# A change to a kernel

A Trainium2 kernel in Tile. Each change is traced through the code before it is run; then its result is given, and at the end why.

## The inputs

From the reference program:

~~~python
D_MODEL = 1024
BATCH = 1
SEQ = 1024
DEPTH = 2
N_MIXERS = 2
N_A = (DEPTH + N_MIXERS - 1) // N_MIXERS
N_B = DEPTH // N_MIXERS
RWKV_HEAD = 64
RWKV_HEADS = D_MODEL // RWKV_HEAD
D_DECAY_LORA = max(32, int(round(1.8 * D_MODEL ** 0.5 / 32)) * 32)
D_AAA_LORA = max(32, int(round(1.8 * D_MODEL ** 0.5 / 32)) * 32)
D_MV_LORA = max(32, int(round(1.3 * D_MODEL ** 0.5 / 32)) * 32)
D_GATE_LORA = max(32, int(round(0.6 * D_MODEL ** 0.8 / 32)) * 32)
GN_EPS = RWKV_HEAD * 1e-5
ATT_HEADS = 16
ATT_HEAD_DIM = D_MODEL // ATT_HEADS
KV_LATENT = 128
IDX_HEADS = 8
IDX_DIM = 64
TOPK_MAX = 256
TOPK_DIV = 4
Q_BLOCK = 128
DSA_PROJ = ATT_HEADS * ATT_HEAD_DIM + KV_LATENT + IDX_HEADS * IDX_DIM + IDX_DIM + IDX_HEADS
REL_BUCKETS = 32
REL_MAX_DIST = 128
FFN_HIDDEN = -(-8 * D_MODEL // (3 * 256)) * 256
DEEPNORM_ALPHA = (2 * DEPTH) ** 0.25
DEEPNORM_BETA = (8 * DEPTH) ** -0.25
LN_EPS = 1e-5
kernel_name = 'hybrid_rwkv7_dsa_deepnorm_adaln'
~~~

The reference program's inputs, by name, type and shape:

~~~text
x: float32 [1, 1024, 1024]
c: float32 [1, 1024]
ada_w: float32 [2, 1024, 6144]
ada_b: float32 [2, 6144]
ln_g: float32 [2, 2, 1024]
ln_b: float32 [2, 2, 1024]
ffn_w_in: float32 [2, 1024, 5632]
ffn_w_out: float32 [2, 2816, 1024]
rwkv_mu: float32 [1, 6, 1024]
rwkv_w_rkv: float32 [1, 3, 1024, 1024]
rwkv_w0: float32 [1, 1024]
rwkv_w1: float32 [1, 1024, 64]
rwkv_w2: float32 [1, 64, 1024]
rwkv_a0: float32 [1, 1024]
rwkv_a1: float32 [1, 1024, 64]
rwkv_a2: float32 [1, 64, 1024]
rwkv_v0: float32 [0, 1024]
rwkv_v1: float32 [0, 1024, 32]
rwkv_v2: float32 [0, 32, 1024]
rwkv_g1: float32 [1, 1024, 160]
rwkv_g2: float32 [1, 160, 1024]
rwkv_k_k: float32 [1, 1024]
rwkv_k_a: float32 [1, 1024]
rwkv_r_k: float32 [1, 16, 64]
rwkv_lnx_g: float32 [1, 1024]
rwkv_lnx_b: float32 [1, 1024]
rwkv_w_out: float32 [1, 1024, 1024]
dsa_w_in: float32 [1, 1024, 1736]
dsa_kv_norm: float32 [1, 128]
dsa_w_uk: float32 [1, 16, 64, 128]
dsa_w_uv: float32 [1, 16, 128, 64]
dsa_w_out: float32 [1, 1024, 1024]
rel_bias: float32 [32, 16]
~~~

## The kernel

This version passes the check below. Parts that the changes do not touch are left out, as marked.

~~~python
import math
from contextlib import ExitStack
import numpy as np
import concourse.bass as bass
import concourse.tile as tile
from concourse import mybir
from concourse._compat import with_exitstack
F32 = mybir.dt.float32
F32R = mybir.dt.float32r
BF16 = mybir.dt.bfloat16
I32 = mybir.dt.int32
I16 = mybir.dt.int16
AF = mybir.ActivationFunctionType
OP = mybir.AluOpType
AX = mybir.AxisListType
PSUM = bass.MemoryType.PSUM
P = 128
T = 1024
D = 1024
KT = D // P
HN = 512
NTT = HN // P
FH = 2816
FT = FH // P
KAPPA = math.exp(-0.5)
ALPHA = 4.0 ** 0.25
LN_EPS = 1e-5
GN_EPS = 64e-5
# ... lines 29 to 32 left out
C_ID, C_CEN, C_SEL, C_M, C_M64, C_RST, C_CS, C_CN, C_E4 = 0, 128, 256, 512, 768, 832, 896, 1024, 1152
C_ALL = 1153
def constants():
# ... lines 36 to 39 left out
    for ft in range(KT):
# ... lines 41 to 52 left out
    oh = np.zeros((32, 384), np.float32)
    for i in range(384):
        n = 255 - i
        if 0 <= n <= 127:
            if n < 16:
                bk = n
            else:
                bk = min(31, 16 + int(np.float32(np.log(np.float32(n / 16.0))) / math.log(8.0) * 16))
            oh[bk, i] += 1.0
            oh[31, i] -= 1.0
    return a, oh
def dap(ap, off, dims):
    return bass.AP(tensor=ap.tensor, offset=ap.offset + off, ap=[list(d) for d in dims])
@with_exitstack
# ... lines 67 to 74 stand in the diff
    cur = []
    def banks(st, name, **bufs):
        cur.append((pool(st, name, space=PSUM), bufs))
        st.callback(cur.pop)
# ... lines 79 to 84 stand in the diff
    V = nc.vector
    A = nc.scalar
    G = nc.gpsimd
    dma = nc.sync.dma_start
    def act(o, i, f=AF.Identity, **kw):
        return A.activation(o, i, f, **kw)
    lastv = [None]
    def sub(eng, lo, x, hi):
        i = eng.tensor_tensor(lo, x, hi.bitcast(F32), op=OP.subtract)
        if eng is V:
            lastv[0] = i
    def hilo(hi, lo, x, eng=G):
        V.tensor_scalar(hi, x, 1.0, None, op0=OP.mult)
        sub(eng, lo, x, hi)
    def gmul(o, x, y):
        G.tensor_tensor(o, x, y, op=OP.mult)
    cst = cp.tile([P, C_ALL], F32, name="cst")
    dma(cst, a["cst"])
    ident = cst[:, C_ID:C_ID + P]
# ... lines 104 to 106 left out
    modf = cp.tile([P, 2, 48], F32, name="modf")
# ... lines 108 to 112 left out
        r2 = p0.tile([P, P], F32, name="r2")
# ... lines 114 to 127 left out
        pt = pst()
# ... lines 129 to 133 left out
        csr = cp.tile([P, 8, 32], F32, name="csr")
        V.tensor_copy(csr, pt[:, 264:272, None].to_broadcast([P, 8, 32]))
    mu = vf[:, 0:48]
    w0, a0, kkv, kav, rkv, lxg, lxb = (vf[:, 48 + 8 * i:56 + 8 * i] for i in range(7))
    lng = lambda l, s: vf[:, NV1 + (2 * l + s) * 8:NV1 + (2 * l + s) * 8 + 8]
    lnb = lambda l, s: vf[:, NV1 + 32 + (2 * l + s) * 8:NV1 + 40 + (2 * l + s) * 8]
    adb = [vf[:, NV1 + 64:NV1 + 112], vf[:, NV1 + 112:NV1 + 160]]
# ... lines 141 to 144 left out
    ones = cp.tile([P, 1], F32, name="ones")
    V.memset(ones, 1.0)
    mhalf = cp.tile([P, 8], F32, name="mhalf")
    V.memset(mhalf, -0.5)
    low = [V, V, G]
    def wst():
        return wp.tile([P, 1024], F32, tag="wst", bufs=3, name="wst")
    def split(st, n=1024, step=512):
        hi, lo = [], []
        for c in range(0, n, step):
            m = min(step, n - c)
            h_ = wp.tile([P, 512], F32R, tag="whi", bufs=6, name="whi")
            l_ = wp.tile([P, 512], F32R, tag="wlo", bufs=6, name="wlo")
            A.copy(h_[:, :m], st[:, c:c + m])
            sub(low[0], l_[:, :m], st[:, c:c + m], h_[:, :m])
            low.append(low.pop(0))
            hi.append(h_)
            lo.append(l_)
        return hi, lo
    def wcols(w, off, ld, ncol=P):
        st = wst()
        dma(st[:, :KT * ncol].rearrange("p (k n) -> p k n", n=ncol), dap(w, off, [[ld, P], [P * ld, KT], [1, ncol]]))
        kp = 512 // ncol
        hi, lo = split(st, KT * ncol, kp * ncol)
        v = lambda t: [t[k // kp][:, k % kp * ncol:k % kp * ncol + ncol] for k in range(KT)]
        return v(hi), v(lo)
    def wrows(w, k0, nk, col, ld):
        st = wst()
        dma(st[:, :nk * 512].rearrange("p (k n) -> p k n", n=512),
            dap(w, k0 * P * ld + col, [[ld, P], [P * ld, nk], [1, 512]]))
        hi, lo = split(st, nk * 512)
        return hi, lo
    def mm3(o, lh, ll, rh, rl, first, last):
        mm(o, lh, rh, start=first, stop=False)
        mm(o, lh, rl, start=False, stop=False)
        mm(o, ll, rh, start=False, stop=last)
    bank = ["g"]
    def proj_fm(w, off, ld, xhi, xlo, ncol=P, c=slice(0, 512)):
        wh, wl = wcols(w, off, ld, ncol)
        o = psx(bank[0])
        for k in range(KT):
# ... lines 186 to 194 stand in the diff
                    dap(a["ada_w"], l * D * 6 * D + 2 * k2 * P * 6 * D + j * 512, [[6 * D, P], [P * 6 * D, 2], [1, 512]]))
                for i in range(2):
                    k = 2 * k2 + i
                    q = 32 * (k % 4)
                    mm(o[q:q + 32, :], csr[:, k, :], st[:, i * 512:i * 512 + 512], start=k < 4, stop=k >= 4,
                       skip_group_check=True)
                if k2 < 3:
# ... lines 202 to 204 left out
            mp = pst()
# ... lines 206 to 209 left out
    def take(gen, n=1000):
        for _ in range(n):
            if next(gen, gen) is gen:
                return
    es = [slice(0, 64), slice(64, 128)]
    def weave(ga, na, gb, nb):
        ia = ib = 0
        while ga or gb:
            if ga and (not gb or ia * nb <= ib * na):
                ia += 1
                ga = None if next(ga, ga) is ga else ga
# ... lines 221 to 242 stand in the diff
        r = tmp()[:48, :P]
        V.tensor_copy(r, pt[:48, :P])
        dma(modd[l], r)
    hsc = cp.tile([P, 4, 8], F32, name="hsc")
    hbi = cp.tile([P, 4, 8], F32, name="hbi")
    def hin_vec(l, s):
        i = 2 * l + s
        sh = modf[:, l, 24 * s:24 * s + 8]
        sc = modf[:, l, 24 * s + 8:24 * s + 16]
        if i == 0:
            V.tensor_scalar(hsc[:, 0, :], sc, 1.0, None, op0=OP.add)
            V.tensor_copy(hbi[:, 0, :], sh)
        else:
            pl, p_s = (i - 1) // 2, (i - 1) % 2
            V.scalar_tensor_tensor(hsc[:, i, :], sc, 1.0, lng(pl, p_s), op0=OP.add, op1=OP.mult)
            V.scalar_tensor_tensor(hbi[:, i, :], sc, 1.0, lnb(pl, p_s), op0=OP.add, op1=OP.mult)
            V.tensor_tensor(hbi[:, i, :], hbi[:, i, :], sh, op=OP.add)
# ... lines 260 to 262 left out
        st = wst()
# ... lines 264 to 270 left out
    with ExitStack() as st:
        ta = pool(st, "ada0")
        take(ada(0, 0, 4, lambda: ta.tile([P, D], F32, tag="ast", bufs=12, name="ast"),
                 lambda: ta.tile([P, 512], F32, tag="pm", bufs=2, name="pm")))
    hin_vec(0, 0)
    zd = [[tc.dram_tile([HN, D], F32, name=f"z{i}_{h}") for h in range(2)] for i in range(3)]
    bkd = [tc.dram_tile([P, KT, 2, HN], F32, name=f"bkd{h}") for h in range(2)]
    vad = [tc.dram_tile([P, 3, KT, HN], F32, name=f"var{h}") for h in range(2)]
    nsd = [tc.dram_tile([KT, P, HN], F32, name=f"nsd{h}") for h in range(2)]
    tsd = [tc.dram_tile([128, 64, 64], F32, name=f"tsd{h}") for h in range(2)]
    t1d = [tc.dram_tile([128, 32, 32], F32, name=f"t1d{h}") for h in range(2)]
    sgd = [tc.dram_tile([160, HN], F32, name=f"sgd{h}") for h in range(2)]
# ... lines 283 to 290 stand in the diff
    def head_rows_out(rows, dst):
        for q in range(4):
            for r in range(2):
                dma(dst[2 * q + 8 * r:2 * q + 8 * r + 2, :], rows[32 * q + 2 * r:32 * q + 2 * r + 2, :])
# ... lines 295 to 297 left out
    def ptile(p1, tag="tmp", bufs=7):
# ... lines 299 to 308 left out
        for ft in range(KT):
# ... lines 310 to 313 left out
        for tt in range(NTT):
# ... lines 315 to 342 left out
        for ft in range(KT):
# ... lines 344 to 354 left out
        for src, r0, n in ((pg, 0, 128), (pg2, 128, 32)):
# ... lines 356 to 364 left out
        tmp = lambda tag="tmp", bufs=7: ptile(p1, tag, bufs)
# ... lines 366 to 403 left out
        xh, xl = mix2(1)
        low_rank_out()
        kt = []
        ss = psu()
        for ft in range(KT):
# ... lines 409 to 417 left out
        xh, xl = mix2(2)
# ... lines 419 to 421 left out
        r64 = p1.tile([P, 64], F32, tag="r64", name="r64")
        flat = lambda t: t.rearrange("a (b c) -> (a b) c", c=64)
# ... lines 424 to 428 left out
        for ft in range(KT):
# ... lines 430 to 464 left out
        xh, xl = mix2(0)
        ss = psu()
        for ft in range(KT):
# ... lines 468 to 482 left out
    def tinv_dve(hf, tp):
        for b in range(2):
            n_ = tp.tile([P, 32, 32], F32, tag="tn", name="tn")
            x_ = tp.tile([P, 32, 32], F32, tag="tx", name="tx")
# ... lines 487 to 490 left out
            for s in range(31):
                m = 31 - s
                t_ = tp.tile([P, 256], F32, tag="tt", bufs=1, name="tt")
                tv = t_[:, :m * (s + 1)].rearrange("p (t j) -> p t j", j=s + 1)
                V.tensor_tensor(tv, n_[:, s + 1:32, s, None].to_broadcast([P, m, s + 1]),
                                x_[:, s, None, 0:s + 1].to_broadcast([P, m, s + 1]), op=OP.mult)
                V.tensor_tensor(x_[:, s + 1:32, 0:s + 1], x_[:, s + 1:32, 0:s + 1], tv, op=OP.add)
                yield
            if b == 0:
                dma(t1d[hf], x_)
            xt = tp.tile([P, 32, 32], F32, tag="tn", name="tn")
# ... lines 502 to 508 stand in the diff
            uq = g * 32 + q * 8
            dma(n1[qs[q]], dap(nsd[hf], (uq % 16 * 64 + 32) * HN + uq // 16 * 64, [[HN, 32], [64 * HN, 8], [1, 32]]))
            dma(t1[qs[q]], dap(t1d[hf], uq * 1024, [[32, 32], [1024, 8], [1, 32]]))
# ... lines 512 to 522 stand in the diff
    with ExitStack() as st:
        zp = pool(st, "zp")
        zz = zp.tile([P, 1024], F32, name="zz")
        V.memset(zz, 0.0)
        for hf in range(2):
            dma(dap(tsd[hf], 32 * 64, [[4096, P], [64, 32], [1, 32]]), zz.rearrange("p (a b) -> p a b", b=32))
    with ExitStack() as st:
# ... lines 530 to 543 left out
        def between1(i):
# ... lines 545 to 555 left out
            else:
                take(ti[1])
                tinv_merge(0, 3, tpA)
        take(hg[0])
        rwkv_proj(0, p1, heads[0], between0)
        take(hg[1])
# ... lines 562 to 573 stand in the diff
        if 2 * l + s == 0:
            return g, None, None
        i = 2 * l + s - 1
        lg, lb = big(), big()
        dma(lg, dap(a["ln_g"], i * D, [[0, P], [1, D]]))
        dma(lb, dap(a["ln_b"], i * D, [[0, P], [1, D]]))
        V.tensor_scalar(lg, lg, ALPHA, None, op0=OP.mult)
        V.tensor_scalar(lb, lb, ALPHA, None, op0=OP.mult)
        return g, lg, lb
    def resid(l, s, hf, tt, lnt, r=None):
        held = r is not None
        if not held:
            r = rz.tile([P, D], F32, tag="R", bufs=4, name="R")
        i = 2 * l + s
        if i == 0:
            dma(r, a["x"][0, hf * HN + tt * P:hf * HN + tt * P + P, :])
            V.tensor_scalar(r, r, ALPHA, None, op0=OP.mult)
        else:
            if not held:
                dma(r, zd[i - 1][hf][tt * P:tt * P + P, :])
            G.tensor_tensor(r, r, lnt[1], op=OP.mult)
            G.tensor_tensor(r, r, lnt[2], op=OP.add)
        return r
    def evac_y(r, o, n, lnt, tp):
        t = tp()
        V.scalar_tensor_tensor(t, lnt[0][:, n * 512:n * 512 + 512], 1.0, o, op0=OP.add, op1=OP.mult)
        V.tensor_tensor(r[:, n * 512:n * 512 + 512], r[:, n * 512:n * 512 + 512], t, op=OP.add)
    def layernorm(l, s, hf, tt, r, tp):
        st6 = tp.tile([P, 2, 6], F32, tag="st6", bufs=2, name="st6")
        for n in range(2):
            V.bn_stats(st6[:, n, :], r[:, n * 512:n * 512 + 512])
        mv = tp.tile([P, 4], F32, tag="mv", bufs=2, name="mv")
        V.bn_aggr(mv[:, 0:2], st6)
        V.tensor_scalar(mv[:, 1:2], mv[:, 1:2], LN_EPS, None, op0=OP.add)
        G.tensor_tensor(mv[:, 2:3], mv[:, 1:2], mhalf[:, 0:1], op=OP.pow)
# ... lines 609 to 615 stand in the diff
        else:
            V.tensor_tensor(r, r, fin[0], op=OP.mult)
# ... lines 618 to 800 stand in the diff
            for tt in range(NTT):
                zt.append(big())
                dma(zt[tt], zd[i - 1][hf][tt * P:tt * P + P, :])
        hi, lo = [], []
        for ft in range(KT):
# ... lines 806 to 846 stand in the diff
        with ExitStack() as st:
            tp = pool(st, f"ffn{l}{hfs[0]}")
# ... lines 849 to 856 stand in the diff
                sl = tp.tile([P, HN], F32, tag="sl", bufs=2, name="sl")
                act(sl[:, c], og[:, c], AF.Silu)
                ou = proj_fm(win, bi + FH + j * P, 2 * FH, *x, c=c)
                V.tensor_tensor(sl[:, c], sl[:, c], ou[:, c], op=OP.mult)
                hilo(h_[:, c], l_[:, c], sl[:, c], V)
            for hf in hfs:
                for g, (j0, j1) in enumerate(FG):
                    hh, hl = [], []
# ... lines 865 to 871 stand in the diff
                                    hl.append(hid())
                                gate_up(j, slice(q * 256, q * 256 + 256), hh[j], hl[j])
                                step(hl[j])
                    for j in range(j0 + len(hh), j1):
                        hh.append(hid())
# ... lines 877 to 890 stand in the diff
                    if g == 2 and hf != hfs[-1]:
# ... lines 892 to 898 stand in the diff
                            step(wl[0])
                            for i_, tt in enumerate(tts):
                                for i in range(nk):
                                    k = k2 + i
                                    mm3(o[i_], hh[k][:, tt * P:tt * P + P], hl[k][:, tt * P:tt * P + P],
                                        wh[i], wl[i], k == 0, k == j1 - j0 - 1)
                        for i_, tt in enumerate(tts):
                            evac_y(rr[tt], o[i_], n, lnt, yt)
                        if tt2 is not None and n == 1:
                            if l == 1 and tt2 == 0:
                                fin.clear()
                                for nm in ("ln_g", "ln_b"):
                                    fin.append(big())
                                    dma(fin[-1], dap(a[nm], 3 * D, [[0, P], [1, D]]))
                            for tt in tts:
                                layernorm(l, 1, hf, tt, rr[tt], tp)
# ... lines 915 to 921 stand in the diff
    rcd = [tc.dram_tile([KT, 8, P], F32, name=f"rcd{h}") for h in range(2)]
    kw = ExitStack()
    with kw:
        ak = pool(kw, "attkeep")
# ... lines 926 to 1085 left out
        def hook(gen, per=1, first=True):
# ... lines 1087 to 1092 left out
        def attention(hf):
            with ExitStack() as st:
# ... lines 1095 to 1111 left out
                for p in range(KT):
# ... lines 1113 to 1121 left out
                    bias = tp.tile([P, 2, 256], F32, tag="bias", bufs=2, name="bias")
                    dma(bias, dap(bsd, 2 * p * P * (BW + 1) + 127, [[BW, P], [P * (BW + 1), 2], [1, 256]]))
                    sm = tp.tile([P, 16], F32, tag="sm", bufs=2, name="sm")
                    for e in range(2):
# ... lines 1126 to 1130 left out
                        lh = tp.tile([P, HN], F32R, tag="lh", bufs=2, name="lh")
# ... lines 1132 to 1162 left out
                        for s in range(nb[3]):
# ... lines 1164 to 1171 left out
                            last = V.tensor_tensor(pl[:, sl_], pt[:, sl_], ph[:, sl_].bitcast(F32), op=OP.subtract)
# ... lines 1173 to 1185 left out
                    pt = pst()
# ... lines 1187 to 1190 left out
                    rb = tp.tile([P, 4, P], F32, tag="rb", name="rb")
                    for e in range(2):
                        dma(rb[64 * e:64 * e + 64], dap(rcd[hf], p * 8 * P + e * P, [[0, 64], [2 * P, 4], [1, P]]))
                    end = p, rb, oT
                finish(*end)
            with ExitStack() as st:
                tp = pool(st, f"atto{hf}")
# ... lines 1198 to 1204 stand in the diff
            kvn = tp.tile([P, P], F32, name="kvn")
            dma(kvn, dap(a["dsa_kv_norm"], 0, [[0, P], [1, P]]))
            kih = tp.tile([P, T], F32R, name="kih")
            kil = tp.tile([P, T], F32R, name="kil")
            bank[0] = "g"
# ... lines 1210 to 1216 left out
        bank[0] = "u"
        zt, x = attention(0)
# ... lines 1219 to 1222 left out
        zt, x = attention(1)
    ffn(1, (1,), zt, x=x)
# ... lines 1225 to 1245 left out
~~~

## The check

Each version is built for the chip and then run in the instruction-level simulator with its race detector on. The run must end, and the outputs must be finite and agree with the reference within bounds. A version can fail by a data race, a semaphore race, a deadlock, NaN or inf, wrong values, a read of memory that it has not written, or a refusal by the build. The simulator fills memory that was never written with NaN and refuses most reads of bytes that still belong to an earlier tile. Tile gives a tile its slot at its first write; tiles of one tag take their slots in the order in which the code first writes them, while other ready work may be reordered; a deadlock over slots is found when the kernel is built.

## Change 1, to the kernel above

~~~diff
--- before.py
+++ after.py
@@ -67,8 +67,10 @@
 def trunk(ctx, tc, a, out):
     nc = tc.nc
     S = ctx.enter_context
-    def pool(st, name, bufs=1, space=None):
+    def pool(st, name, bufs=1, space=None, side=None):
         kw = {} if space is None else {"space": space}
+        if side:
+            kw["side"] = side
         return st.enter_context(tc.tile_pool(name=name, bufs=bufs, reuse_waits="tile", **kw))
     cp = pool(ctx, "const")
     wp = pool(ctx, "w")
@@ -79,6 +81,7 @@
     def psx(tag):
         p, bufs = cur[-1]
         return p.tile([P, 512], F32, tag=tag, bufs=bufs[tag], name="ps" + tag)
+    duo = lambda n: [psg(), psx("x") if n and "x" in cur[-1][1] else psg()]
     psg, pst, psu = (lambda: psx("g")), (lambda: psx("t")), (lambda: psx("u"))
     quad = lambda: [psg(), psg(), psg(), psx("x")]
     mm = nc.tensor.matmul
@@ -186,9 +189,9 @@
             mm3(o[:ncol, c], wh[k], wl[k], xhi[k][:, c], xlo[k][:, c], k == 0, k == KT - 1)
         return o
     modd = [tc.dram_tile([48, P], F32, name=f"modd{l}") for l in range(2)]
-    def ada(l, j0, j1, stage, tmp):
+    def ada(l, j0, j1, stage, tmp, tag="l"):
         for j in range(j0, j1):
-            o = psx("l")
+            o = psx(tag)
             for k2 in range(4):
                 st = stage()
                 dma(st.rearrange("p (k n) -> p k n", n=512),
@@ -221,22 +224,6 @@
             else:
                 ib += 1
                 gb = None if next(gb, gb) is gb else gb
-    def ada_v(l, j, stage, tmp):
-        acc = tmp()
-        for k2 in range(4):
-            st = stage()
-            dma(st.rearrange("p (k n) -> p k n", n=512),
-                dap(a["ada_w"], l * D * 6 * D + 2 * k2 * P * 6 * D + j * 512, [[6 * D, P], [P * 6 * D, 2], [1, 512]]))
-            for i in range(2):
-                k = 2 * k2 + i
-                if k == 0:
-                    V.tensor_scalar(acc, st[:, 0:512], csr[:, 0, 0:1], None, op0=OP.mult)
-                else:
-                    V.scalar_tensor_tensor(acc, st[:, i * 512:i * 512 + 512], csr[:, k, 0:1], acc, op0=OP.mult, op1=OP.add)
-        mp = pst()
-        for i in range(4):
-            mm(mp[:, i:i + 1], acc[:, i * P:(i + 1) * P], ones, start=i == 0, stop=True, skip_group_check=True)
-        V.tensor_tensor(modf[:, l, j * 4:j * 4 + 4], mp[:, 0:4], adb[l][:, j * 4:j * 4 + 4], op=OP.add)
     def ada_done(l, tmp):
         pt = pst()
         nc.tensor.transpose(pt[:48, :P], modf[:, l, :], ident)
@@ -283,8 +270,7 @@
     rsd = [tc.dram_tile([16, HN], F32, name=f"rsd{h}") for h in range(2)]
     ssd = [tc.dram_tile([16, HN], F32, name=f"ssd{h}") for h in range(2)]
     bod = [tc.dram_tile([16, HN], F32, name=f"bod{h}") for h in range(2)]
-    vsd = [tc.dram_tile([8, 2, HN], F32, name=f"vsd{h}") for h in range(2)]
-    vrd = [tc.dram_tile([8, 2, HN], F32, name=f"vrd{h}") for h in range(2)]
+    vrd = [tc.dram_tile([16, 256], F32, name=f"vrd{q}") for q in range(4)]
     f1 = cp.tile([P, KT, 16], F32, name="f1")
     f2 = cp.tile([P, KT, 16], F32, name="f2")
     hcar = cp.tile([P, KT], F32, name="hcar")
@@ -502,7 +488,7 @@
             V.tensor_copy(xt, x_.rearrange("p t j -> p j t"))
             dma(dap(tsd[hf], b * (32 * 64 + 32), [[4096, P], [64, 32], [1, 32]]), xt)
             yield
-    def tinv_merge(hf, g, tp):
+    def tinv_merge(hf, g, tp, tag="t"):
         n1, t1, t2 = (tp.tile([P, 8, 32], F32, tag=f"m{i}", name=f"m{i}") for i in range(3))
         qs = [slice(32 * q, 32 * q + 32) for q in range(4)]
         for q in range(4):
@@ -512,11 +498,11 @@
             dma(t2[qs[q]], dap(tsd[hf], uq * 4096 + 32 * 64 + 32, [[64, 32], [4096, 8], [1, 32]]))
         for lh in (n1, t1):
             r_ = tp.tile([P, 8, 32], F32, tag="mr", bufs=2, name="mr")
-            for q in range(4):
-                o = pst()
-                for u in range(8):
-                    mm(o[qs[q], u * 32:u * 32 + 32], lh[qs[q], u, :], t2[qs[q], u, :], start=True, stop=True)
-                A.copy(r_[qs[q]].rearrange("p a b -> p (a b)"), o[qs[q], :256])
+            o = psx(tag)
+            for u in range(8):
+                for q in range(4):
+                    mm(o[qs[q], u * 32:u * 32 + 32], lh[qs[q], u, :], t2[qs[q], u, :], start=True, stop=True, skip_group_check=True)
+            A.copy(r_.rearrange("p a b -> p (a b)"), o[:, :256])
             t2 = r_
         for q in range(4):
             dma(dap(tsd[hf], (g * 32 + q * 8) * 4096 + 32, [[64, 32], [4096, 8], [1, 32]]), r_[qs[q]])
@@ -562,12 +548,11 @@
         rwkv_proj(1, p1, heads[1], between1)
     sa.close()
     low[:] = [V, V, G]
-    banks(ctx, "psB", t=2, u=2, g=3, x=1)
+    sb = ExitStack()
+    banks(sb, "psB", t=1, u=2, g=2, b=2, c=1)
+    bank[0] = "u"
     rz = pool(ctx, "rz")
     gbp = pool(ctx, "gb")
-    hp = pool(ctx, "hin")
-    def hint():
-        return hp.tile([P, HN], F32R, tag="hin", bufs=16, name="hin")
     def ln_tiles(l, s, big):
         g = gbp.tile([P, D], F32, tag="G", name="G")
         dma(g, dap(modd[l], (24 * s + 16) * P, [[0, P], [1, D]]))
@@ -609,7 +594,7 @@
         V.scalar_tensor_tensor(mv[:, 3:4], mv[:, 0:1], -1.0, mv[:, 2:3], op0=OP.mult, op1=OP.mult)
         act(r, r, scale=mv[:, 2:3], bias=mv[:, 3:4])
         i = 2 * l + s
-        if i == 2:
+        if i == 2 or (i == 0 and hf == 0):
             pass
         elif i < 3:
             dma(zd[i][hf][tt * P:tt * P + P, :], r)
@@ -618,183 +603,34 @@
             V.tensor_tensor(r, r, fin[1], op=OP.add)
             dma(out[0, hf * HN + tt * P:hf * HN + tt * P + P, :], r)
     fin = []
-    def out_proj(w, l, s, hf, xh, xl, tp, big, yt):
-        lnt = ln_tiles(l, s, big)
-        rr = [resid(l, s, hf, tt, lnt) for tt in range(NTT)]
+    def hin_pair(i, zt, hi, lo, c0, tmp):
+        for f0 in range(0, KT, 2):
+            pt = pst()
+            for f in range(2):
+                for j in range(2):
+                    nc.tensor.transpose(pt[:, (2 * f + j) * P:(2 * f + j + 1) * P], zt[j][:, (f0 + f) * P:(f0 + f + 1) * P], ident)
+            for f in range(2):
+                ft, c, o = f0 + f, slice(c0, c0 + 256), pt[:, f * 256:f * 256 + 256]
+                t = tmp()[:, 0:256]
+                act(hi[ft][:, c], o, scale=hsc[:, i, ft:ft + 1], bias=hbi[:, i, ft:ft + 1])
+                V.tensor_scalar(t, o, hsc[:, i, ft:ft + 1], hbi[:, i, ft:ft + 1], op0=OP.mult, op1=OP.add)
+                V.tensor_tensor(lo[ft][:, c], t, hi[ft][:, c].bitcast(F32), op=OP.subtract)
+    def out_pair(w, l, s, hf, q, xh, xl, c0, lnt, rr, tp):
+        c = [slice(c0 + i * P, c0 + i * P + P) for i in range(2)]
         for n in range(2):
-            o = quad()
+            o = duo(n)
             for k2 in range(KT // 2):
                 wh, wl = wrows(w, 2 * k2, 2, n * 512, D)
-                for tt in range(NTT):
-                    for i in range(2):
-                        k = 2 * k2 + i
-                        mm3(o[tt], xh[k][:, tt * P:tt * P + P], xl[k][:, tt * P:tt * P + P], wh[i], wl[i],
-                            k == 0, k == KT - 1)
-            for tt in range(NTT):
-                evac_y(rr[tt], o[tt], n, lnt, yt)
-        for tt in range(NTT):
-            layernorm(l, s, hf, tt, rr[tt], tp)
-        return rr
-    with ExitStack() as st:
-        p2 = pool(st, "core")
-        ct = [(p2.tile([P, KT, 2, 64], F32, name=f"ctbk{i}"), p2.tile([P, KT, 64], F32, name=f"ctv{i}"),
-               p2.tile([P, 4, KT, 64], F32, name=f"ctar{i}")) for i in range(2)]
-        ttp = [p2.tile([P, KT, 2, 64], F32, name=f"ttp{i}") for i in range(2)]
-        uv = [p2.tile([P, 2, KT, 64], F32, name=f"uv{i}") for i in range(2)]
+                for i in range(2):
+                    for j in range(2):
+                        k = 2 * k2 + j
+                        mm3(o[i], xh[k][:, c[i]], xl[k][:, c[i]], wh[j], wl[j], k == 0, k == KT - 1)
+                yield
+            for i in range(2):
+                evac_y(rr[i], o[i], n, lnt, lambda: tp.tile([P, 512], F32, tag="yt", bufs=2, name="yt"))
         for i in range(2):
-            V.memset(ct[i][2][64:128, 0:2], 0.0)
-            V.memset(ct[i][2][0:64, 2:4], 0.0)
-            G.memset(ttp[i], 0.0)
-            G.memset(uv[i], 0.0)
-        s_cur = p2.tile([P, KT, 64], F32, tag="S", bufs=2, name="S")
-        V.memset(s_cur, 0.0)
-        mask2 = cst[:, None, C_M:C_M + 256].to_broadcast([P, 2, 256])
-        def load_chunk(hf, c):
-            (cbk, cv, car), tt_ = ct[c % 2], ttp[c % 2]
-            t = slice(c * 64, c * 64 + 64)
-            fl = lambda v: v.rearrange("p a f t -> p (a f) t")
-            dma(fl(cbk), fl(bkd[hf][:, :, :, t]))
-            dma(cv, vad[hf][:, 0, :, t])
-            for e in range(2):
-                dma(fl(car[64 * e:64 * e + 64, 2 * e:2 * e + 2]), fl(vad[hf][64 * e:64 * e + 64, 1:3, :, t]))
-            for e in range(2):
-                dma(tt_[64 * e:64 * e + 64, :, e, :], dap(tsd[hf], (c * 16 + e) * 4096, [[64, 64], [2 * 4096, KT], [1, 64]]))
-        def pre_chunk(hf, c):
-            (cbk, cv, car), w_ = ct[c % 2], uv[c % 2]
-            load_chunk(hf, c)
-            g1 = []
-            for p in range(0, KT, 2):
-                o = psg()
-                for i in range(2):
-                    for e in range(2):
-                        u = (2 * i + e) * P
-                        mm(o[:, u:u + P], cbk[:, p + i].rearrange("p a t -> p (a t)"),
-                           car[:, 2 * e:2 * e + 2, p + i, :], start=True, stop=True)
-                g = p2.tile([P, 2, 2, P], F32, tag="g1", bufs=5, name="g1")
-                V.tensor_tensor(g.rearrange("p a e t -> p a (e t)"), o.rearrange("p (a x) -> p a x", x=256), mask2, op=OP.mult)
-                g1.append(g)
-            bk = []
-            for p in range(0, KT, 4):
-                o = pst()
-                for i in range(4):
-                    nc.tensor.transpose(o[:, i * P:i * P + P], cbk[:, p + i].rearrange("p a t -> p (a t)"), ident)
-                b = p2.tile([P, 4, 2, 64], F32, tag="bk", bufs=4, name="bk")
-                A.copy(b.rearrange("p a e j -> p (a e j)"), o)
-                bk.append(b)
-            o = pst()
-            for p in range(KT):
-                for e in range(2):
-                    r0 = 64 * (1 - e)
-                    mm(o[r0:r0 + 64, p * 64:p * 64 + 64], cv[:, p, :], cst[:, C_CEN + 64 * e:C_CEN + 64 * e + 64],
-                       start=True, stop=True)
-            for e in range(2):
-                r0 = 64 * (1 - e)
-                A.copy(w_[r0:r0 + 64, e].rearrange("p a i -> p (a i)"), o[r0:r0 + 64, :])
-            return g1, bk
-        def chain_chunk(hf, c, s_cur, g1, bk, yq, ss):
-            (cbk, cv, car), tt_, w_ = ct[c % 2], ttp[c % 2], uv[c % 2]
-            z = psu()
-            for p in range(KT):
-                for e in range(2):
-                    r0 = 64 * e
-                    zz_ = z[r0:r0 + 64, p * 64:p * 64 + 64]
-                    mm(zz_, car[:, 2 * e, p, :], s_cur[:, p, :], start=True, stop=False)
-                    mm(zz_, g1[p // 2][:, p % 2, e, 0:64], w_[:, e, p, :], start=False, stop=True)
-            zs = p2.tile([P, KT, 64], F32, tag="zs", bufs=2, name="zs")
-            V.tensor_copy(zs.rearrange("p a i -> p (a i)"), z)
-            o = psu()
-            for p in range(KT):
-                for e in range(2):
-                    mm(o[64 * e:64 * e + 64, p * 64:p * 64 + 64], tt_[:, p, e, :], zs[:, p, :], start=True, stop=True)
-            V.tensor_copy(w_[0:64, 0].rearrange("p a i -> p (a i)"), o[0:64, :])
-            A.copy(w_[64:128, 1].rearrange("p a i -> p (a i)"), o[64:128, :])
-            gc = hf * 8 + c
-            s_new = None
-            if gc < 15:
-                o = psu()
-                for p in range(KT):
-                    for e in range(2):
-                        mm(o[64 * e:64 * e + 64, p * 64:p * 64 + 64], bk[p // 4][:, p % 4, e, :], w_[:, e, p, :], start=True, stop=True)
-                s_new = p2.tile([P, KT, 64], F32, tag="S", bufs=2, name="S")
-                fac = p2.tile([P, KT], F32, tag="fac", bufs=2, name="fac")
-                G.tensor_tensor(fac, f1[:, :, gc], f2[:, :, gc + 1], op=OP.mult)
-                V.tensor_tensor(s_new.rearrange("p a i -> p (a i)"), o, s_cur.rearrange("p a i -> p (a i)"), op=OP.add)
-                V.tensor_tensor(s_new, s_new, fac[:, :, None].to_broadcast([P, KT, 64]), op=OP.mult)
-            o = psg()
-            for p in range(KT):
-                for e in range(2):
-                    yy = o[64 * e:64 * e + 64, p * 64:p * 64 + 64]
-                    mm(yy, s_cur[:, p, :], car[:, 2 * e + 1, p, :], start=True, stop=False)
-                    mm(yy, w_[:, e, p, :], g1[p // 2][:, p % 2, e, 64:128], start=False, stop=True)
-            o3 = o.rearrange("p (a t) -> p a t", t=64)
-            c4 = c % 4
-            A.copy(yq[:, :, c4 * 64:c4 * 64 + 64], o3)
-            sq = p2.tile([P, KT, 64], F32, tag="sq", bufs=2, name="sq")
-            act(sq, o3, AF.Square)
-            mm(ss[32 * c4:32 * c4 + 32, :], cst[:, C_SEL:C_SEL + 32], sq.rearrange("p a t -> p (a t)"), start=True, stop=True,
-               skip_group_check=True)
-            return s_new
-        def post_q(hf, q, yq, ss, oh, ol):
-            rs = p2.tile([P, HN], F32, tag="rs", bufs=1, name="rs")
-            A.copy(rs, ss)
-            for c4 in range(4):
-                dma(vsd[hf][4 * q + c4], rs[32 * c4:32 * c4 + 2, :])
-            r64 = p2.tile([64, 64], F32, tag="r64", name="r64")
-            flat = lambda t: t[4 * q:4 * q + 4].rearrange("c e (b t) -> (c e b) t", t=64)
-            dma(r64, flat(vsd[hf]))
-            V.tensor_scalar(r64, r64, 1.0 / 64, GN_EPS, op0=OP.mult, op1=OP.add)
-            act(r64, r64, AF.Sqrt)
-            V.reciprocal(r64, r64)
-            dma(flat(vrd[hf]), r64)
-            t0 = q * 256
-            sg = p2.tile([P, 256], F32, tag="sg", bufs=2, name="sg")
-            sg2 = p2.tile([32, 256], F32, tag="sg2", bufs=1, name="sg2")
-            dma(sg, sgd[hf][0:128, t0:t0 + 256])
-            dma(sg2, sgd[hf][128:160, t0:t0 + 256])
-            g2 = wst()
-            dma(g2, a["rwkv_g2"][0, 0:128, :])
-            g2b = wst()
-            dma(g2b[0:32, :], a["rwkv_g2"][0, 128:160, :])
-            for ft in range(KT):
-                o = psg()[:, 0:256]
-                mm(o, g2[:, ft * P:ft * P + P], sg, start=True, stop=False)
-                mm(o, g2b[0:32, ft * P:ft * P + P], sg2, start=False, stop=True)
-                rb = p2.tile([P, 4, 64], F32, tag="rb", bufs=2, name="rb")
-                bb = p2.tile([P, 256], F32, tag="bb", bufs=2, name="bb")
-                for e in range(2):
-                    dma(rb[64 * e:64 * e + 64], dap(vrd[hf], (4 * q * 2 + e) * HN + ft * 64, [[0, 64], [2 * HN, 4], [1, 64]]))
-                    dma(bb[64 * e:64 * e + 64, :], dap(bod[hf], (2 * ft + e) * HN + t0, [[0, 64], [1, 256]]))
-                vt = p2.tile([P, 256], F32, tag="vt", bufs=2, name="vt")
-                dma(vt, vad[hf][:, 0, ft, t0:t0 + 256])
-                gmul(bb, bb, vt)
-                r2 = rb.rearrange("p a b -> p (a b)")
-                V.tensor_tensor(r2, r2, yq[:, ft, :], op=OP.mult)
-                V.scalar_tensor_tensor(r2, r2, lxg[:, ft:ft + 1], bb, op0=OP.mult, op1=OP.add)
-                V.scalar_tensor_tensor(r2, r2, lxb[:, ft:ft + 1], o, op0=OP.add, op1=OP.mult)
-                A.copy(oh[ft][:, t0:t0 + 256], r2)
-                V.tensor_tensor(ol[ft][:, t0:t0 + 256], r2, oh[ft][:, t0:t0 + 256].bitcast(F32), op=OP.subtract)
-        pend = []
-        pre = pre_chunk(0, 0)
-        for hf in range(2):
-            oh = [hint() for _ in range(KT)]
-            ol = [hint() for _ in range(KT)]
-            for q in range(2):
-                yq = p2.tile([P, KT, 256], F32, tag="yq", bufs=2, name="yq")
-                ss = psu()
-                for c in range(4 * q, 4 * q + 4):
-                    s_cur = chain_chunk(hf, c, s_cur, *pre, yq, ss)
-                    gc = hf * 8 + c + 1
-                    if gc < 16:
-                        pre = pre_chunk(gc // 8, gc % 8)
-                    if 2 <= gc < 6:
-                        tinv_merge(1, gc - 2, p2)
-                post_q(hf, q, yq, ss, oh, ol)
-            out_proj(a["rwkv_w_out"], 0, 0, hf, oh, ol, p2, None,
-                     lambda: p2.tile([P, 512], F32, tag="yt", bufs=2, name="yt"))
-    bank[0] = "u"
-    bp = pool(ctx, "big")
-    def big():
-        return bp.tile([P, D], F32, tag="z4", bufs=8, name="z4")
+            layernorm(l, s, hf, 2 * q + i, rr[i], tp)
+        yield
     def hin_prep(i, hf, zt=None):
         if zt is None:
             zt = []
@@ -806,41 +642,249 @@
             pt = pst()
             for tt in range(NTT):
                 nc.tensor.transpose(pt[:, tt * P:tt * P + P], zt[tt][:, ft * P:ft * P + P], ident)
-            t = bp.tile([P, HN], F32, tag="hf32", bufs=2, name="hf32")
+            t = hf32()
             hi.append(hint())
             lo.append(hint())
             act(hi[ft], pt, scale=hsc[:, i, ft:ft + 1], bias=hbi[:, i, ft:ft + 1])
             V.tensor_scalar(t, pt, hsc[:, i, ft:ft + 1], hbi[:, i, ft:ft + 1], op0=OP.mult, op1=OP.add)
             V.tensor_tensor(lo[ft], t, hi[ft].bitcast(F32), op=OP.subtract)
         return hi, lo
-    def hin_pair(i, q, zt, hi, lo):
-        for f0 in range(0, KT, 2):
-            pt = pst()
-            for f in range(2):
-                for j in range(2):
-                    nc.tensor.transpose(pt[:, (2 * f + j) * P:(2 * f + j + 1) * P], zt[2 * q + j][:, (f0 + f) * P:(f0 + f + 1) * P], ident)
-            for f in range(2):
-                ft, c, o = f0 + f, slice(q * 256, q * 256 + 256), pt[:, f * 256:f * 256 + 256]
-                t = bp.tile([P, HN], F32, tag="hf32", bufs=2, name="hf32")[:, 0:256]
-                act(hi[ft][:, c], o, scale=hsc[:, i, ft:ft + 1], bias=hbi[:, i, ft:ft + 1])
-                V.tensor_scalar(t, o, hsc[:, i, ft:ft + 1], hbi[:, i, ft:ft + 1], op0=OP.mult, op1=OP.add)
-                V.tensor_tensor(lo[ft][:, c], t, hi[ft][:, c].bitcast(F32), op=OP.subtract)
-    def out_pair(w, l, s, hf, q, xh, xl, lnt, rr, tp):
-        c = [slice(q * 256 + i * P, q * 256 + i * P + P) for i in range(2)]
-        for n in range(2):
-            o = [psg(), psx("gx"[n])]
-            for k2 in range(KT // 2):
-                wh, wl = wrows(w, 2 * k2, 2, n * 512, D)
+    QN = 256
+    flat = lambda v: v.rearrange("p a b -> p (a b)")
+    one = dict(start=True, stop=True, skip_group_check=True)
+    cs_ = ExitStack()
+    p2 = pool(cs_, "core", side="right")
+    ttp = [p2.tile([P, KT, 64], F32, name=f"ttp{i}") for i in range(2)]
+    uv = [p2.tile([P, 2, KT, 64], F32, name=f"uv{i}") for i in range(2)]
+    for i in range(2):
+        G.memset(uv[i], 0.0)
+    state = [p2.tile([P, KT, 64], F32, tag="S", bufs=2, name="S")]
+    V.memset(state[0], 0.0)
+    fs = ExitStack()
+    fq = pool(fs, "ffnq")
+    oq = lambda: fq.tile([P, QN], F32R, tag="oq", bufs=32, name="oq")
+    yt = lambda: fq.tile([P, 512], F32, tag="yt", bufs=2, name="yt")
+    def pre_chunk(gc, res):
+        hf, c = gc // 8, gc % 8
+        t = slice(c * 64, c * 64 + 64)
+        w_ = uv[gc % 2]
+        cbk = p2.tile([P, KT, 2, 64], F32, tag="cbk", bufs=2, name="cbk")
+        cv = p2.tile([P, KT, 64], F32, tag="cv", bufs=2, name="cv")
+        car = p2.tile([P, 2, KT, 64], F32, tag="car", bufs=2, name="car")
+        fa = lambda v: v.rearrange("p f a t -> p (f a) t")
+        dma(fa(cbk), fa(bkd[hf][:, :, :, t]))
+        dma(fa(car), fa(vad[hf][:, 1:3, :, t]))
+        dma(cv, vad[hf][:, 0, :, t])
+        for e in range(2):
+            dma(ttp[gc % 2][es[e]], dap(tsd[hf], (c * 16 + e) * 4096, [[64, 64], [2 * 4096, KT], [1, 64]]))
+        g1 = [[None, None], [None, None]]
+        bk = []
+        for h in range(2):
+            for e in range(2):
+                o = psx("b")
+                for i in range(4):
+                    p = 4 * h + i
+                    mm(o[:, i * P:i * P + P], flat(cbk[es[e], p]), car[es[e], :, p, :], **one)
+                g = p2.tile([P, 4, P], F32, tag="g1", bufs=6, name="g1")
+                m = cst[:, None, C_M + e * P:C_M + e * P + P].to_broadcast([P, 4, P])
+                V.tensor_tensor(g, o.rearrange("p (a x) -> p a x", x=P), m, op=OP.mult)
+                g1[e][h] = g
+                yield
+            o = psx("b")
+            for i in range(4):
+                nc.tensor.transpose(o[:, i * P:i * P + P], flat(cbk[:, 4 * h + i]), ident)
+            b = p2.tile([P, 4, 2, 64], F32, tag="bk", bufs=3, name="bk")
+            A.copy(b.rearrange("p a e j -> p (a e j)"), o)
+            bk.append(b)
+            yield
+        o = psx("b")
+        for p in range(KT):
+            for e in range(2):
+                mm(o[es[1 - e], p * 64:p * 64 + 64], cv[:, p, :], cst[:, C_CEN + 64 * e:C_CEN + 64 * e + 64], **one)
+        for e in range(2):
+            A.copy(flat(w_[es[1 - e], e]), o[es[1 - e], :])
+        res += [car, g1, bk]
+        yield
+    def chain_chunk(gc, res, yq, st_, nxt):
+        c = gc % 4
+        car, g1, bk = res
+        tt_, w_, s_cur = ttp[gc % 2], uv[gc % 2], state[-1]
+        psc = lambda: psx("c")
+        kw = dict(skip_group_check=True)
+        both = [(p, e, slice(p * 64, p * 64 + 64)) for p in range(KT) for e in range(2)]
+        z = psc()
+        for p, e, c_ in both:
+            mm(z[es[e], c_], car[es[e], 0, p, :], s_cur[es[e], p, :], start=True, stop=False, **kw)
+            mm(z[es[e], c_], g1[e][p // 4][:, p % 4, 0:64], w_[:, e, p, :], start=False, stop=True, **kw)
+        zs = p2.tile([P, KT, 64], F32, tag="zs", name="zs")
+        V.tensor_copy(flat(zs), z)
+        yield
+        take(nxt, 2)
+        o = psc()
+        for p, e, c_ in both:
+            mm(o[es[e], c_], tt_[es[e], p, :], zs[es[e], p, :], **one)
+        V.tensor_copy(flat(w_[0:64, 0]), o[0:64, :])
+        A.copy(flat(w_[64:128, 1]), o[64:128, :])
+        yield
+        take(nxt, 1)
+        if gc < 15:
+            o = psc()
+            for p, e, c_ in both:
+                mm(o[es[e], c_], bk[p // 4][:, p % 4, e, :], w_[:, e, p, :], **one)
+            s_new = p2.tile([P, KT, 64], F32, tag="S", bufs=2, name="S")
+            fac = p2.tile([P, KT], F32, tag="fac", bufs=2, name="fac")
+            G.tensor_tensor(fac, f1[:, :, gc], f2[:, :, gc + 1], op=OP.mult)
+            V.tensor_tensor(flat(s_new), o, flat(s_cur), op=OP.add)
+            V.tensor_tensor(s_new, s_new, fac[:, :, None].to_broadcast([P, KT, 64]), op=OP.mult)
+            state.append(s_new)
+        yield
+        take(nxt, 2)
+        o = psx("b")
+        for p, e, c_ in both:
+            mm(o[es[e], c_], s_cur[es[e], p, :], car[es[e], 1, p, :], start=True, stop=False, **kw)
+            mm(o[es[e], c_], w_[:, e, p, :], g1[e][p // 4][:, p % 4, 64:128], start=False, stop=True, **kw)
+        A.copy(yq[:, :, c * 64:c * 64 + 64], o.rearrange("p (a t) -> p a t", t=64))
+        sq = p2.tile([P, KT, 64], F32, tag="sq", name="sq")
+        act(flat(sq), o, AF.Square)
+        yield
+        take(nxt)
+        ss = psx("b")
+        for p in range(KT):
+            mm(ss[0:64, 2 * p:2 * p + 2], sq[:, p, :], cst[:, C_SEL:C_SEL + 2], **one)
+        V.tensor_scalar(st_[:, c * 16:c * 16 + 16], ss[0:64, 0:16], 1.0 / 64, GN_EPS, op0=OP.mult, op1=OP.add)
+        yield
+    def post(Q, yq, st_, oh, ol):
+        hf, t0 = Q // 2, Q % 2 * QN
+        act(st_, st_, AF.Sqrt)
+        V.reciprocal(st_, st_)
+        pt = psx("b")
+        for c in range(4):
+            nc.tensor.transpose(pt[0:16, c * 64:c * 64 + 64], st_[:, c * 16:c * 16 + 16], ident[0:64, 0:64])
+        vr = p2.tile([16, QN], F32, tag="vr", name="vr")
+        A.copy(vr, pt[0:16, 0:QN])
+        dma(vrd[Q], vr)
+        sg = p2.tile([P, QN], F32, tag="sg", name="sg")
+        sg2 = p2.tile([P, QN], F32, tag="sg2", name="sg2")
+        dma(sg, sgd[hf][0:128, t0:t0 + QN])
+        for q in range(4):
+            dma(sg2[32 * q:32 * q + 32, :], sgd[hf][128:160, t0:t0 + QN])
+        g2 = wst()
+        dma(g2, a["rwkv_g2"][0, 0:128, :])
+        g2b = p2.tile([P, 256], F32, tag="g2b", name="g2b")
+        dma(g2b, dap(a["rwkv_g2"], 128 * D, [[256, 4], [D, 32], [1, 256]]))
+        yield
+        for ft in range(KT):
+            r2 = p2.tile([P, QN], F32, tag="rb", bufs=2, name="rb")
+            bb = p2.tile([P, QN], F32, tag="bb", bufs=2, name="bb")
+            for e in range(2):
+                dma(r2[es[e], :], dap(vrd[Q], (2 * ft + e) * QN, [[0, 64], [1, QN]]))
+                dma(bb[es[e], :], dap(bod[hf], (2 * ft + e) * HN + t0, [[0, 64], [1, QN]]))
+            vt = p2.tile([P, QN], F32, tag="vt", bufs=2, name="vt")
+            dma(vt, vad[hf][:, 0, ft, t0:t0 + QN])
+            o = psx("b")[:, 0:QN]
+            mm(o, g2[:, ft * P:ft * P + P], sg, start=True, stop=False)
+            q = slice(ft // 2 * 32, ft // 2 * 32 + 32)
+            mm(o, g2b[q, ft % 2 * P:ft % 2 * P + P], sg2[q, :], start=False, stop=True)
+            gmul(bb, bb, vt)
+            V.tensor_tensor(r2, r2, yq[:, ft, :], op=OP.mult)
+            V.scalar_tensor_tensor(r2, r2, lxg[:, ft:ft + 1], bb, op0=OP.mult, op1=OP.add)
+            V.scalar_tensor_tensor(r2, r2, lxb[:, ft:ft + 1], o, op0=OP.add, op1=OP.mult)
+            oh.append(oq())
+            ol.append(oq())
+            A.copy(oh[ft], r2)
+            sub(G, ol[ft], r2, oh[ft])
+            yield
+    def core(Q, oh, ol):
+        yq = p2.tile([P, KT, QN], F32, tag="yq", name="yq")
+        st_ = p2.tile([64, 64], F32, tag="st", name="st_")
+        for gc in range(4 * Q, 4 * Q + 4):
+            if 4 <= gc < 8:
+                tinv_merge(1, gc - 4, p2, "b")
+            r2 = []
+            for _ in chain_chunk(gc, nxt0.pop(), yq, st_, pre_chunk(gc + 1, r2) if gc < 15 else iter(())):
+                yield
+            nxt0.append(r2)
+        for _ in post(Q, yq, st_, oh, ol):
+            yield
+    FQ = ((0, 6), (6, 12), (12, 17), (17, 22))
+    def gate_up(l, j, x, c, h_, l_, tp, lo, n=512):
+        og = proj_fm(a["ffn_w_in"], l * D * 2 * FH + j * P, 2 * FH, *x, c=c)
+        sl = tp.tile([P, n], F32, tag="sl", bufs=2, name="sl")
+        act(sl[:, c], og[:, c], AF.Silu)
+        yield
+        ou = proj_fm(a["ffn_w_in"], l * D * 2 * FH + FH + j * P, 2 * FH, *x, c=c)
+        V.tensor_tensor(sl[:, c], sl[:, c], ou[:, c], op=OP.mult)
+        hilo(h_[:, c], l_[:, c], sl[:, c], lo)
+        yield
+    def ffn_quarter(Q, x, rr, lnt, groups):
+        for g in groups:
+            j0, j1 = FQ[g]
+            hh, hl = [], []
+            if g == 0:
+                hin_pair(1, rr, *x, 0, lambda: fq.tile([P, QN], F32, tag="hf", bufs=2, name="hf"))
+            for j in range(j0, j1):
+                for t in (hh, hl):
+                    t.append(fq.tile([P, QN], F32R, tag="hid", bufs=12, name="hid"))
+                for _ in gate_up(0, j, x, slice(0, QN), hh[-1], hl[-1], fq, G, QN):
+                    yield
+            if g == 0:
                 for i in range(2):
-                    for j in range(2):
-                        k = 2 * k2 + j
-                        mm3(o[i], xh[k][:, c[i]], xl[k][:, c[i]], wh[j], wl[j], k == 0, k == KT - 1)
+                    resid(0, 1, 0, 2 * Q + i, lnt, rr[i])
+            for n in range(2):
+                o = duo(n)
+                for k2 in range(0, j1 - j0, 2):
+                    nk = min(2, j1 - j0 - k2)
+                    wh, wl = wrows(a["ffn_w_out"], j0 + k2, nk, n * 512, D)
+                    for i in range(2):
+                        for j in range(nk):
+                            k = k2 + j
+                            mm3(o[i], hh[k][:, i * P:i * P + P], hl[k][:, i * P:i * P + P], wh[j], wl[j], k == 0, k == j1 - j0 - 1)
+                    yield
+                for i in range(2):
+                    evac_y(rr[i], o[i], n, lnt, yt)
+        if groups[-1] == 3:
+            for i in range(2):
+                layernorm(0, 1, 0, 2 * Q + i, rr[i], fq)
+            yield
+    lnt0 = fq.tile([P, D], F32, name="gate0"), None, None
+    dma(lnt0[0], dap(modd[0], 16 * P, [[0, P], [1, D]]))
+    lnt1 = [fq.tile([P, D], F32, name=f"lnt{i}") for i in range(3)]
+    for t, v, o in ((lnt1[0], modd[0], 40 * P), (lnt1[1], a["ln_g"], 0), (lnt1[2], a["ln_b"], 0)):
+        dma(t, dap(v, o, [[0, P], [1, D]]))
+    for t in lnt1[1:]:
+        V.tensor_scalar(t, t, ALPHA, None, op0=OP.mult)
+    x_ = [([], []) for Q in range(4)]
+    rr_ = {}
+    def rwkv_out(Q):
+        rr_[Q] = [resid(0, 0, Q // 2, 2 * (Q % 2) + i, lnt0) for i in range(2)]
+        return out_pair(a["rwkv_w_out"], 0, 0, Q // 2, Q % 2, *x_[Q], 0, lnt0, rr_[Q], fq)
+    def chain(*gens):
+        for g in gens:
+            for _ in g():
                 yield
-            for i in range(2):
-                evac_y(rr[2 * q + i], o[i], n, lnt, lambda: tp.tile([P, 512], F32, tag="yt", bufs=2, name="yt"))
-        for i in range(2):
-            layernorm(l, s, hf, 2 * q + i, rr[2 * q + i], tp)
-        yield
+    nxt0 = [[]]
+    take(pre_chunk(0, nxt0[0]))
+    weave(core(0, *x_[0]), 29, ada(1, 0, 12, wst, yt, "g"), 48)
+    ada_done(1, yt)
+    hin_vec(1, 0)
+    hin_vec(1, 1)
+    weave(chain(*[lambda Q=Q: core(Q, *x_[Q]) for Q in (1, 2, 3)]), 87,
+          chain(lambda: rwkv_out(0), lambda: ffn_quarter(0, x_[0], rr_[0], lnt1, (0, 1, 2, 3)), lambda: rwkv_out(1),
+                lambda: ffn_quarter(1, x_[1], rr_[1], lnt1, (0, 1))), 140)
+    cs_.close()
+    hp = pool(ctx, "hin", side="right")
+    bp = pool(ctx, "big", side="right")
+    big = lambda: bp.tile([P, D], F32, tag="z4", bufs=8, name="z4")
+    hint = lambda: hp.tile([P, HN], F32R, tag="hin", bufs=16, name="hin")
+    hf32 = lambda: bp.tile([P, HN], F32, tag="hf32", bufs=2, name="hf32")
+    take(rwkv_out(2))
+    take(rwkv_out(3))
+    take(ffn_quarter(1, x_[1], rr_[1], lnt1, (2,)))
+    x = hin_prep(1, 1)
+    take(ffn_quarter(1, x_[1], rr_[1], lnt1, (3,)))
+    fs.close()
+    sb.close()
+    banks(ctx, "psC", t=2, u=2, g=3, x=1)
     FG = ((0, 8), (8, 15), (15, 22))
     NPAIR = 5
     def ffn(l, hfs, zt=None, step=lambda gate: None, x=None):
@@ -849,8 +893,8 @@
             yt = lambda: tp.tile([P, 512], F32, tag="yt", bufs=2, name="yt")
             win, wo = a["ffn_w_in"], a["ffn_w_out"]
             bi, bo_ = l * D * 2 * FH, l * FH * D
-            pairs = x is not None
-            if not pairs:
+            pairs = x is not None and zt is not None
+            if x is None:
                 x = hin_prep(2 * l + 1, hfs[0], zt)
             def gate_up(j, c, h_, l_):
                 og = proj_fm(win, bi + j * P, 2 * FH, *x, c=c)
@@ -865,7 +909,7 @@
                     hid = lambda: tp.tile([P, HN], F32R, tag="hid", bufs=16, name="hid")
                     if g == 0 and pairs:
                         for q in range(2):
-                            hin_pair(2 * l + 1, q, zt, *x)
+                            hin_pair(2 * l + 1, zt[2 * q:2 * q + 2], *x, q * 256, hf32)
                             for j in range(NPAIR):
                                 if q == 0:
                                     hh.append(hid())
@@ -877,14 +921,6 @@
                         hl.append(hid())
                         gate_up(j, slice(0, HN), hh[-1], hl[-1])
                         step(hl[-1])
-                        if l == 0 and hf == 0 and j < 20 and j % 2 == 0:
-                            ada_v(1, j // 2, big, yt)
-                        if l == 0 and hf == 1 and j < 4 and j % 2 == 0:
-                            ada_v(1, 10 + j // 2, big, yt)
-                        if l == 0 and hf == 1 and j == 6:
-                            ada_done(1, yt)
-                            hin_vec(1, 0)
-                            hin_vec(1, 1)
                     if g == 0:
                         lnt = ln_tiles(l, 1, big)
                         rr = [resid(l, 1, hf, tt, lnt, zt and zt[tt]) for tt in range(NTT)]
@@ -892,7 +928,7 @@
                         x = hin_prep(2 * l + 1, hf + 1)
                     for tt2, n in ([(None, 0), (None, 1)] if g < 2 or l == 0 else [(0, 0), (0, 1), (1, 0), (1, 1)]):
                         tts = range(NTT) if tt2 is None else range(2 * tt2, 2 * tt2 + 2)
-                        o = quad() if tt2 is None else [psg(), psx("gx"[n])]
+                        o = quad() if tt2 is None else duo(n)
                         for k2 in range(0, j1 - j0, 2):
                             nk = min(2, j1 - j0 - k2)
                             wh, wl = wrows(wo, j0 + k2, nk, bo_ + n * 512, D)
@@ -915,7 +951,7 @@
                 if l == 0:
                     for tt in range(NTT):
                         layernorm(l, 1, hf, tt, rr[tt], tp)
-    ffn(0, (0, 1))
+    ffn(0, (1,), x=x)
     LDW = 1736
     win = a["dsa_w_in"]
     qd = [tc.dram_tile([KT, P, HN], F32, name=f"qd{h}") for h in range(2)]
@@ -1198,7 +1234,7 @@
                 lnt = ln_tiles(1, 0, big)
                 rr = [resid(1, 0, hf, tt, lnt) for tt in range(NTT)]
                 for q in range(2):
-                    take(out_pair(a["dsa_w_out"], 1, 0, hf, q, oh, ol, lnt, rr, tp))
+                    take(out_pair(a["dsa_w_out"], 1, 0, hf, q, oh, ol, q * 256, lnt, rr[2 * q:2 * q + 2], tp))
                 return rr, (oh, ol)
         with ExitStack() as st:
             tp = pool(st, "dsaproj")
~~~

### Trace

1. The diff, hunk by hunk.
- `pool` gains `side`; `duo` is added; `ada` gains a bank tag; `ada_v` is removed.
- `vsd` goes; `vrd` becomes four [16,256] DRAM tiles.
- `tinv_merge` uses one PSUM tile per product, tag selectable.
- PSUM pool `psB` becomes t=1, u=2, g=2, b=2, c=1; `bank[0]` is "u".
- `layernorm` skips the store for i=0, hf=0. `out_proj` and the old core go; `hin_pair` and `out_pair` take explicit offsets.
- New generators: `pre_chunk`, `chain_chunk`, `post`, `core`, `ffn_quarter`, with pools `core` (right) and `ffnq`, woven with `ada`.
- `big`, `hin` and `psC` open later; `ffn(0, (1,), x=x)` follows; `attention` passes pair slices.

2. PSUM banks. 1+2+2+2+1 = 8 in `psB`. After `sb.close()`, `psC` is 2+2+3+1 = 8. Does every `psx` tag exist? `duo` tests `"x" in cur[-1][1]` and takes two "g" banks under `psB`. `ada` is passed "g", `tinv_merge` "b", `proj_fm` uses "u", and `hin_pair` and `ada_done` use "t". All exist.

3. `ada(1, 0, 12, wst, yt, "g")` replaces `ada_v`. `wst()` is [P,1024], which fits the rearranged DMA; `yt()` is [P,512], and `ada_done` slices `[:48, :P]`. `hin_vec(1, 0)` follows `ada_done`. The final columns of `modf[:, 1]` are written before they are read, as far as printed lines show.

4. `tinv_merge(1, gc - 4, ...)` runs for gc 4 to 7. Chunk 8 is loaded by `pre_chunk(8)` inside the chain of gc 7, after group 3 is traced. Groups cover `g * 32 + q * 8`, that is 32 blocks, two chunks each, so 0 to 127 are covered. The written blocks precede the loads.

5. R tiles, `bufs=4`. rr_[0] takes two and rr_[1] two. rr_[2] can take rr_[0]'s after `ffn_quarter(0, ...)`. Does rr_[3] need rr_[1], still used by groups 2 and 3? rr_[2] ends with its `layernorm` store to `zd[0][1]`, so its two slots come back to the free pool. rr_[3] takes those. No cycle.

6. `oq`, `bufs=32`. x_[0] and x_[1] take 16 each. x_[2] starts after 29 + 20 + 1 core steps of 87, about step 80 of 140 on the other side. The other side finishes `rwkv_out(0)` (9 yields) and `ffn_quarter(0)` (44 + 24 + 1 = 69) by 78. x_[0] has no later reader, so its slots are free without waiting on x_[2].

7. Interleave inside `chain_chunk`. `pre_chunk` yields seven times: g(h0,e0), g(h0,e1), bk0, g(h1,e0), g(h1,e1), bk1, w_. The chain takes 2 after z, 1 after o, 2 after the state update, and the rest after the sq stage. For gc=0, `take(pre_chunk(0, nxt0[0]))` has written four g1 tiles a0 to a3 and two bk tiles.
- `take(nxt, 2)`: b0 and b1, so g1 holds 6 of `bufs=6`.
- `take(nxt, 1)`: bk tile 3 of `bufs=3`.
- `take(nxt, 2)`: b2 and b3.
- bk tile 4 comes after the state product, the last reader of the old bk tiles, so that tag drains.

8. Can b2 get a g1 slot? a0 to a3 are read at z through `g1[e][p // 4][:, p % 4, 0:64]`, and again at `mm(o[es[e], c_], w_[:, e, p, :], g1[e][p // 4][:, p % 4, 64:128], ...)`. That second product loops over all p and e, so it reads all four. It stands after `take(nxt, 2)`. None of the four is released before it, and b0 and b1 are needed by chunk 1. b2's mask multiply on VectorE therefore waits for the second product of chunk 0.

9. Could the scheduler simply run that product first, since ready work may be reordered? Its output is `o = psx("b")`, with b=2. The "b" tiles are first written in code order: o for b2, o for b3, then this o. The matmuls for b2 and b3 need only `cbk` and `car` of chunk 1, so they take both banks. The bank for b2 is freed only when its mask multiply has read it; that multiply needs a g1 slot. The bank for b3 is freed only after b3's multiply, whose g1 slot comes after b2's in tag order. The third "b" tile finds no bank. The cycle is: g1 slot for b2, then release of an a tile, then the second product, then a "b" bank, then b2's mask multiply. No reordering breaks it, because the tag order fixes who gets the banks.

10. Does it need a particular chunk? gc=0 already meets it: 4 + 2 + 1 = 7 g1 tiles against 6.

11. Space, bytes per partition in KiB: `ffnq` 32+12+2+2+4+4+12 = 68; `core` about 81 (constants 12, S 4, cbk/cv/car 20, g1 12, bk 6, zs/yq/sq 12, post and merge about 15); `w` 36; `rz` 16; `gb` 4; `const` about 8 from the printed tiles. That is near 213, above the about 208 that the Trainium skill's SBUF page gives as usable after the descriptor scratch. The constants are partly left out and the builder's own reserve is not printed, so this is a real second risk, not a settled one.

12. Operands. `g2b` is loaded as four 32-row blocks, and `g2b[q, ...]` and `sg2[q, :]` share partitions. GpSimd gets only SBUF operands in `gmul`, `sub(G, ...)` and `fac`. The Trainium skill's PSUM page bars GpSimd from PSUM; none of these touches it.

13. Weighing. The slot cycle of steps 8 and 9 stands on every schedule and needs only printed lines; the build should find it. The space total might refuse the kernel instead. Forecast: a deadlock over g1 slots and "b" banks at the first chunk.

Verdict before the run: it deadlocks (chance of passing: 4 in 100).

### Result

The version was refused by the build.

~~~text
ValueError: Not enough space for pool "ffnq" with 68.1875 kb per partition, max_allocated=0 in MemoryType.SB. There was 62.03125 kb per partition left
  Pool allocated at kernel.py:74
  line 1279, in kernel: trunk(tc, args, out)
~~~

## Trying a fix

Step 11 names this space fault: `ffnq` wants 68.1875 KiB and 62.03125 are left, 6.15625 short. Sharing idle slots (`G` for `gate0`, `yt` for `hf`, `zs` for `sq`) recovers 8. Steps 8 and 9 hold too, so the second `take(nxt, 2)` is deferred past the `o` product.

~~~diff
--- before.py
+++ after.py
@@ -739,5 +739,4 @@
             state.append(s_new)
         yield
-        take(nxt, 2)
         o = psx("b")
         for p, e, c_ in both:
@@ -745,5 +744,5 @@
             mm(o[es[e], c_], w_[:, e, p, :], g1[e][p // 4][:, p % 4, 64:128], start=False, stop=True, **kw)
         A.copy(yq[:, :, c * 64:c * 64 + 64], o.rearrange("p (a t) -> p a t", t=64))
-        sq = p2.tile([P, KT, 64], F32, tag="sq", name="sq")
+        sq = p2.tile([P, KT, 64], F32, tag="zs", name="sq")
         act(flat(sq), o, AF.Square)
         yield
@@ -822,5 +821,5 @@
             hh, hl = [], []
             if g == 0:
-                hin_pair(1, rr, *x, 0, lambda: fq.tile([P, QN], F32, tag="hf", bufs=2, name="hf"))
+                hin_pair(1, rr, *x, 0, yt)
             for j in range(j0, j1):
                 for t in (hh, hl):
@@ -847,6 +846,5 @@
                 layernorm(0, 1, 0, 2 * Q + i, rr[i], fq)
             yield
-    lnt0 = fq.tile([P, D], F32, name="gate0"), None, None
-    dma(lnt0[0], dap(modd[0], 16 * P, [[0, P], [1, D]]))
+    lnt0 = ln_tiles(0, 0, None)
     lnt1 = [fq.tile([P, D], F32, name=f"lnt{i}") for i in range(3)]
     for t, v, o in ((lnt1[0], modd[0], 40 * P), (lnt1[1], a["ln_g"], 0), (lnt1[2], a["ln_b"], 0)):
~~~

`ffnq` falls to 62.1875 KiB and `core` by 2, leaving 64.03125. The shared tiles are dead before reuse: `zs` is read before `sq` is written, and `G` is next wanted in `ffn`. With the take deferred, g1 peaks at six and the product finds a "b" bank. The `x_[3]` tiles need the slots of `x_[2]`, which `rwkv_out(2)` can release independently. A race or slot fault in the untested new core remains the chief risk. Chance of passing: 77 in 100.

The patched version passed the check.

The pass bears out the space total: `ffnq` at 62.1875 KiB fits beside the smaller `core`. It cures the fault for the check; the patched version was not run on a chip. No run had the space edits without the deferred take, so the cycle stays read from code. Given up are two early `pre_chunk` takes and separate slots for `gate0`, `hf` and `sq`. Putting `vr` into the `vt` tag would free 1 KiB more.

## Why change 1 failed

A pool is reserved whole: every tag counts its largest tile times its `bufs`, and all pools open together must fit. The limit is the about 208 KiB per partition that the Trainium skill's SBUF page gives as usable. Before the change `core` closed before `big` opened, and no FFN pool was open beside it. The change keeps `ffnq` open throughout the new core.

On a chip. The build refuses this version, so no program exists and nothing reaches a chip.

The trace in hindsight. Step 11 formed the right total, "near 213, above the about 208", then called it "not a settled one" because constants were partly left out. Unprinted tiles can only add to a sum already over the limit. With `cst` as the only constant, at 4.5 KiB, the printed tiles already reach about 210.

Step 13 then ranked the slot cycle first. The message is about a pool's size, so the build refused the kernel for space and reported no deadlock.

The cycle of steps 8 and 9 follows from the printed lines but was not run. The patched version does not have it: the second `take(nxt, 2)` is gone, so only two `g1` tiles of the next chunk precede the product that reads `g1[e][p // 4][:, p % 4, 64:128]`, making 4 + 2 against `bufs=6`. The rest come in `take(nxt)` after that product.

To carry over. When a change opens new pools beside kept ones, add for every printed tag its largest tile times its `bufs`. A lower bound already above the usable SBUF size settles a refusal, whatever deadlock may stand behind it.
